# A change to a kernel

A Trainium2 kernel in raw Bass. Each change is traced through the code before it is run; then its result is given, and at the end why.

## The inputs

From the reference program:

~~~python
D_MODEL = 1024
BATCH = 1
SEQ = 128
DEPTH = 1
DEC_BATCH = 1
DEC_SEQ = 512
PAST_LEN = 128
GRID_W = 64
N_HEADS = 8
N_KV_HEADS = 2
GROUP = N_HEADS // N_KV_HEADS
HEAD_DIM = 64
ATTN_WIDTH = N_HEADS * HEAD_DIM
KV_WIDTH = N_KV_HEADS * HEAD_DIM
WINDOW = 128
BLOCK = 128
ROPE_THETA = 10000.0
AXIS_DIM = HEAD_DIM // 2
AXIS_FREQS = AXIS_DIM // 2
CONV_CH = D_MODEL - ATTN_WIDTH
CONV_K = 31
CONV_PAD = CONV_K // 2
IN_WIDTH = ATTN_WIDTH + 2 * KV_WIDTH + 2 * CONV_CH
MIX_WIDTH = ATTN_WIDTH + CONV_CH
N_KEYS = 128
N_EXPERTS = N_KEYS * N_KEYS
PEER_HEADS = 8
PEER_QDIM = 256
PEER_HALF = PEER_QDIM // 2
PEER_TOPK = 16
PEER_TOKEN_BLOCK = 128
EPS = 1e-6
kernel_name = "hybrid_dit_swa_conformer_peer_step"
_drawn_inputs = setup_inputs
def setup_inputs(seed: int = 0) -> dict:
    key = jax.random.key(seed)
    ks = jax.random.split(key, 24)
    f = jnp.float32
    n = lambda k, shape, s: jax.random.normal(k, shape, f) * s
    return {
        "x_prompt": n(ks[0], (BATCH, SEQ, D_MODEL), 1.0),
        "x_sample": n(ks[1], (DEC_BATCH, DEC_SEQ, D_MODEL), 1.0),
        "cache_k": n(ks[2], (DEC_BATCH, DEPTH, PAST_LEN, N_KV_HEADS, HEAD_DIM), 1.0),
        "cache_v": n(ks[3], (DEC_BATCH, DEPTH, PAST_LEN, N_KV_HEADS, HEAD_DIM), 1.0),
        "c": n(ks[4], (DEC_BATCH, D_MODEL), 1.0),
        "c_ctx": n(ks[5], (D_MODEL,), 1.0),
        "norm1": 1.0 + n(ks[6], (DEPTH, D_MODEL), 0.01),
        "norm2": 1.0 + n(ks[7], (DEPTH, D_MODEL), 0.01),
        "w_ada": n(ks[8], (DEPTH, D_MODEL, 6 * D_MODEL), 0.5 * D_MODEL ** -0.5),
        "b_ada": n(ks[9], (DEPTH, 6 * D_MODEL), 0.02),
        "w_in": n(ks[10], (DEPTH, D_MODEL, IN_WIDTH), D_MODEL ** -0.5),
        "w_out": n(ks[11], (DEPTH, MIX_WIDTH, D_MODEL), MIX_WIDTH ** -0.5),
        "q_norm": 1.0 + n(ks[12], (DEPTH, HEAD_DIM), 0.01),
        "k_norm": 1.0 + n(ks[13], (DEPTH, HEAD_DIM), 0.01),
        "attn_sink": n(ks[14], (DEPTH, N_HEADS), 0.5),
        "conv_dw": n(ks[15], (DEPTH, CONV_K, CONV_CH), CONV_K ** -0.5),
        "conv_dw_b": n(ks[16], (DEPTH, CONV_CH), 0.02),
        "conv_ln_g": 1.0 + n(ks[17], (DEPTH, CONV_CH), 0.01),
        "conv_ln_b": n(ks[18], (DEPTH, CONV_CH), 0.02),
        "conv_pw": n(ks[19], (DEPTH, CONV_CH, CONV_CH), CONV_CH ** -0.5),
        "peer_wq": n(ks[20], (DEPTH, D_MODEL, PEER_HEADS * PEER_QDIM), D_MODEL ** -0.5),
        "peer_keys": n(ks[21], (DEPTH, PEER_HEADS, 2, N_KEYS, PEER_HALF), PEER_HALF ** -0.5),
        "peer_u": n(ks[22], (DEPTH, N_EXPERTS, D_MODEL), D_MODEL ** -0.5),
        "peer_v": n(ks[23], (DEPTH, N_EXPERTS, D_MODEL), 1.0),
    }
def setup_inputs(seed=0):
    import zlib
    import numpy as np
    out = dict(_drawn_inputs(seed))
    spreads = {}
    factors = {'cache_k': 3.197,
     'cache_v': 11.356,
     'norm1': 5.718,
     'norm2': 11.131,
     'q_norm': 8.0,
     'k_norm': 5.518,
     'attn_sink': 8.0,
     'conv_dw_b': 4.348,
     'conv_ln_g': 36.58,
     'conv_ln_b': 17.754}
    for name, (base, spread) in spreads.items():
        noise = np.random.default_rng([zlib.crc32(name.encode()), seed]).standard_normal(out[name].shape)
        drawn = base * np.exp(spread * noise) if base else spread * noise
        out[name] = __import__('jax').numpy.asarray(drawn.astype(out[name].dtype))
    for name, factor in factors.items():
        out[name] = (out[name] * factor).astype(out[name].dtype)
    return out
~~~

## The kernel

This version passes the check below. Parts that the changes do not touch are left out, as marked.

~~~python
from contextlib import ExitStack
import concourse.bass as bass
from concourse import mybir
F32 = mybir.dt.float32
F32R = mybir.dt.float32r
BF16 = mybir.dt.bfloat16
U32 = mybir.dt.uint32
ACT = mybir.ActivationFunctionType
ALU = mybir.AluOpType
AX_X = mybir.AxisListType.X
P = 128
D = 1024
DC = D // P
T_L, T_P = 512, 128
N = T_L + T_P
TILES = N // P
TP = TILES - 1
ORDER = (4, 3, 2, 1, 0)
N_GATHER = 2
N_DENSE = TILES - N_GATHER
ND = N_DENSE * P
HEADS, KV, HD = 8, 2, 64
QC = HEADS * HD // P
QK = QC + 1
CC = 4
TAPS, PAD = 31, 15
NY = T_L + PAD + T_P
YP = T_L + PAD
PH = 8
SB = 2 * PH
TOP = 16
SLOTS = PH * TOP
KEYS = 128
EPS = 1e-6
SCALE = HD ** -0.5
MASKED = -1e30
RUNS = [(0, 1, 16), (1, 1, 8), (2, 1, 5), (3, 1, 4), (4, 1, 3), (5, 3, 2), (8, 8, 1)]
CAND = sum(n * w for _, n, w in RUNS)
RING = 4
N_ADA1, N_IN, N_G1, N_PW, N_OUT, N_ADA2, N_WQ, N_G2 = 16, 14, 8, 4, 8, 16, 16, 8
S_ADA1, S_IN, S_G1, S_PW, S_OUT, S_ADA2, S_WQ, S_G2, S_END = 0, 16, 30, 38, 42, 50, 66, 82, 90
V_NORM1, V_NORM2, V_BADA, V_COND, V_QG, V_KG, V_CW, V_CB, V_LG, V_LB, V_SINK = 0, 8, 16, 64, 80, 81, 82, 206, 210, 214, 218
V_END = V_SINK + HEADS
C_ID, C_ROT, C_MASK, C_IOTA, C_SUM, C_SPREAD, C_COS, C_SIN, C_END = 0, 128, 256, 896, 1024, 1074, 1714, 2226, 2738
M_SH1, M_SC1, M_G1, M_SH2, M_SC2, M_G2 = (8 * i for i in range(6))
GSTEPS = SLOTS // 16
SEARCH_STEPS = 5 * SB + 2 * len(RUNS) + 8 * PH + 8
GR = 4
GB = 16
JB = 8
STEPS = KEYS // JB
TG = 32
NG = ND // TG
QUAD = 4
# ... lines 55 to 67 left out
UNITS = attention_units()
def build(nc, x_in, wblk, vecs, consts, kctx, vctx, keys, table, ublk, y_out, o_k, o_v):
    ctx = ExitStack()
    with ctx:
        def sb(name, shape, dt=F32):
            return ctx.enter_context(nc.sbuf_tensor(name, shape, dt))
        def sem(name):
            return ctx.enter_context(nc.semaphore(name))
        x = sb("x", [P, DC, N])
        vec = sb("vec", [P, V_END])
        con = sb("con", [P, C_END])
        ones = sb("ones", [P, P])
        mod = sb("mod", [P, 48, 2])
        gain = sb("gain", [P, 2, 2, DC])
        scond = sb("scond", [P, DC, 2])
# ... lines 83 to 101 left out
        def view(c0, *shape):
            n = 1
            for k in shape:
                n *= k
            flat = slab[:, c0:c0 + n]
            names = "abcd"[:len(shape)]
            if len(shape) == 1:
                return flat
            return flat.rearrange(f"p ({' '.join(names)}) -> p {' '.join(names)}", **dict(zip(names, shape)))
        h = view(0, DC, N)
        ring = view(5120, RING, DC, P)
        keyT = view(9216, SB, P)
        z = view(11264, QK, N)
        GLW = PAD + T_L + PAD + T_P + PAD
        gl = view(14464, CC, GLW)
# ... lines 117 to 121 left out
        rb = view(33776, NY)
        rq = view(34432, N)
        kc = view(35072, P)
        vc = view(35200, P)
        zsq = view(14464, QK, N)
        ga, gg = view(19824, CC, 512), view(23920, CC, 512)
        gap, ggp = view(21872, CC, P), view(25968, CC, P)
        rope = view(17204, 2, 2, 512)
        q = view(11264, SB, N)
        scr = view(28016, SB, P)
        hit = view(28016, 2, TOP, CAND)
# ... lines 133 to 148 left out
        g_dram = nc.dram_tensor("g_dram", [NG, P, KEYS * TG], F32).ap()
        psum = ctx.enter_context(nc.psum_tensor("psum", [P, 8, 512], F32))
        def bank(b, n=1):
            return psum[:, b:b + n, :].rearrange("p a n -> p (a n)")
        ld_vec = sem("ld_vec"); ld_x = sem("ld_x"); ld_con = sem("ld_con"); ones_set = sem("ones_set"); cond_set = sem("cond_set")
        mod_set = sem("mod_set"); blk_done = sem("blk_done"); squares = sem("squares"); sums = sem("sums"); sums_read = sem("sums_read")
        inverse = sem("inverse"); root = sem("root"); scaled = sem("scaled"); h_ready = sem("h_ready"); lin_act = sem("lin_act")
        lin_dve = sem("lin_dve"); spread = sem("spread"); znorm = sem("znorm"); rot_done = sem("rot_done"); rot_read = sem("rot_read")
        qk_ready = sem("qk_ready"); sc_done = sem("sc_done"); sc_read = sem("sc_read"); mx_ready = sem("mx_ready"); ex_done = sem("ex_done")
        p_ready = sem("p_ready"); tp_done = sem("tp_done"); tp_read = sem("tp_read"); pv_done = sem("pv_done"); attn_ready = sem("attn_ready")
        conv_step = sem("conv_step"); centred = sem("centred"); yscaled = sem("yscaled"); y_ready = sem("y_ready"); sk_done = sem("sk_done")
# ... lines 160 to 167 left out
        ring_in = [sem(f"ring_in{i}") for i in range(RING)]
# ... lines 169 to 171 left out
        def V(col, n=1):
            return vec[:, col:col + n]
        ident = con[:, C_ID:C_ID + P]
        lin, stat = (bank(0, 2), bank(2, 2)), bank(4, 2)
# ... lines 176 to 183 left out
        def _(sp):
            def load(blk, n):
                def one(j, i=None):
                    at = blk + j
                    src = wblk[at] if i is None else wblk[bass.ds(i * RING + at, 1)].rearrange("a p c n -> (a p) c n")
                    sp.wait_ge(blk_done, at - RING + 1 if i is None else i * RING + (at - RING + 1))
                    sp.dma_start(ring[:, at % RING], src).then_inc(ring_in[at % RING], 16)
                whole = n // RING
                with sp.Fori(0, whole) as i:
                    for j in range(RING):
                        one(j, i)
                for j in range(whole * RING, n):
                    one(j)
            sp.dma_start(vec[:], vecs).then_inc(ld_vec, 16)
            for j in range(RING):
                sp.dma_start(ring[:, j], wblk[j]).then_inc(ring_in[j], 16)
            sp.dma_start(x[:], x_in).then_inc(ld_x, 16)
            for dst, src in ((con[:], consts), (kc, kctx), (vc, vctx), (keyT, keys)):
                sp.dma_start(dst, src).then_inc(ld_con, 16)
            load(RING, S_END - RING)
            for b in range(NG):
                sp.wait_ge(g_laid, 8 * (b + 1))
                sp.dma_start(g_dram[g_group(b)], gbuf[:, b % 2].rearrange("p k t -> p (k t)")).then_inc(g_out[b % 2], 16)
            for b in range(2):
                sp.wait_ge(g_out[b], 16 * (NG // 2))
# ... lines 209 to 235 left out
        def _(pe):
            def weights(seq, i=None):
                n = 16 * (seq // RING + 1)
                pe.wait_ge(ring_in[seq % RING], n if i is None else i * 16 + n)
                return ring[:, seq % RING]
            def ada(seq, n):
                with pe.Fori(0, n // RING) as i:
                    for j in range(RING):
                        w = weights(seq + j, i)
                        for c in range(DC):
                            last = pe.matmul(psum[:, 7, bass.ds(i * (2 * RING) + 2 * j, 2)], w[:, c, :], scond[:, c, :],
                                             start=(c == 0), stop=(c == DC - 1))
                        last.then_inc(blk_done, 1)
            def both(dst, w, src, l0, p0, start, stop):
                pe.matmul(dst[:, 0:512], w, src[:, l0:l0 + T_L], start=start, stop=stop)
                return pe.matmul(dst[:, 512:N], w, src[:, p0:p0 + T_P], start=start, stop=stop)
            def column_sum(src, chunks, k):
                if k:
                    pe.wait_ge(sums_read, k)
                for c in range(chunks):
                    last = both(stat, ones[:], src[:, c, :], 0, T_L, c == 0, c == chunks - 1)
                last.then_inc(sums, 1)
            def linear(dst, w, src, chunks=DC, p0=T_L):
                for c in range(chunks):
                    last = both(dst, w[:, c, :], src[:, c, :], 0, p0, c == 0, c == chunks - 1)
                last.then_inc(blk_done, 1)
            pe.wait_ge(ones_set, 1)
            pe.wait_ge(cond_set, 1)
            ada(S_ADA1, N_ADA1)
            pe.wait_ge(squares, 1)
            column_sum(h, DC, 0)
            pe.wait_ge(ld_con, 64)
            pe.wait_ge(h_ready, DC)
            for b in range(N_IN):
                if b >= 2:
                    pe.wait_ge(lin_act, b - 1)
                w = weights(S_IN + b)
                if b == 1:
                    for t in range(TILES):
                        for c in range(DC):
                            last = pe.matmul(lin[1][:, t * P:(t + 1) * P], h[:, c, t * P:(t + 1) * P], w[:, c, :],
                                             start=(c == 0), stop=(c == DC - 1))
                    last.then_inc(blk_done, 1)
                else:
                    linear(lin[b % 2], w, h)
                if b == 8:
                    pe.wait_ge(sums_read, 1)
                    for c in range(QK):
                        last = both(stat[0:2 * QK], con[:, C_SUM + 10 * c:C_SUM + 10 * c + 10], zsq[:, c, :], 0, T_L, c == 0, c == QK - 1)
                    last.then_inc(sums, 1)
            pe.wait_ge(mod_set, 1)
            ada(S_G1, N_G1)
            pe.wait_ge(root, 2)
            for c in range(QK):
                pe.wait_ge(sums_read, 2) if c < 1 else pe.wait_ge(znorm, c)
                both(stat, con[0:2 * QK, C_SPREAD + P * c:C_SPREAD + P * (c + 1)], rq[0:2 * QK, :], 0, T_L, True, True).then_inc(spread, 1)
            pe.wait_ge(mod_set, 2)
            for c in range(QK):
                pe.wait_ge(znorm, c + 1)
                if c >= 2:
                    pe.wait_ge(rot_read, c - 1)
                pe.matmul(psum[:, 6 + c % 2, :], con[:, C_ROT:C_ROT + P], z[:, c, 0:T_L], start=True, stop=True).then_inc(rot_done, 1)
            def score(un):
                t, g, spans, _, _ = UNITS[un]
                part = slice(HD * g, HD * g + HD)
                for c in range(QC):
                    k = 4 * un + c
                    if k >= 2:
                        pe.wait_ge(sc_read, k - 1)
                    for at, own, t0, m in spans:
                        kt = z[part, 0, t0 * P:(t0 + m) * P] if own else kc[part, :]
                        last = pe.matmul(psum[:, 6 + c % 2, at * P:(at + m) * P], z[part, 1 + c, t * P:(t + 1) * P], kt, start=True, stop=True)
                    last.then_inc(sc_done, 1)
            def values(un):
                t, g, spans, _, nk = UNITS[un]
                for c in range(QC):
                    k = 4 * un + c
                    pe.wait_ge(p_ready, k + 1)
                    if k >= 2:
                        pe.wait_ge(tp_read, k - 1)
                    for b in range(nk):
                        last = pe.transpose(psum[:, 2 * (k % 2), b * P:(b + 1) * P], sm[:, un % 2, c, b * P:(b + 1) * P], ident)
                    last.then_inc(tp_done, 1)
                pe.wait_ge(tp_read, 4 * un + 4)
                if un >= 2:
                    pe.wait_ge(attn_ready, un - 1)
                kb = 0
                for at, own, t0, m in spans:
                    for j in range(m):
                        v = vtok[:, t0 + j, HD * g:HD * g + HD] if own else vc[:, HD * g:HD * g + HD]
                        last = pe.matmul(psum[HD * g:HD * g + HD, 1 + 2 * (un % 2), :], v, pt[:, un % 2, at + j].rearrange("p h n -> p (h n)"),
                                         start=(kb == 0), stop=(kb == nk - 1))
                        kb += 1
                last.then_inc(pv_done, 1)
            pe.wait_ge(lin_act, N_IN)
            pe.wait_ge(rot_read, QK)
            score(0)
            for un in range(len(UNITS)):
                if un + 1 < len(UNITS):
                    if un + 1 == 2:
                        pe.wait_ge(qk_ready, QK)
                    score(un + 1)
                values(un)
            pe.wait_ge(conv_step, CC * TAPS)
            for k, src in ((2, y), (3, None)):
                pe.wait_ge(znorm, QK)
                if k == 3:
                    pe.wait_ge(sums_read, 3)
                    pe.wait_ge(squares, 2)
                    src = view(0, CC, NY)
                for c in range(CC):
                    pe.matmul(psum[:, 4, :], ones[:], src[:, c, 0:512], start=(c == 0), stop=(c == CC - 1))
                    last = pe.matmul(psum[:, 5, 0:NY - 512], ones[:], src[:, c, 512:NY], start=(c == 0), stop=(c == CC - 1))
                last.then_inc(sums, 1)
            pe.wait_ge(y_ready, CC)
            pe.wait_ge(attn_ready, len(UNITS))
            for b in range(N_PW):
                if b >= 2:
                    pe.wait_ge(lin_act, N_IN + b - 1)
                linear(lin[b % 2], weights(S_PW + b), y, CC, YP)
            pe.wait_ge(lin_act, N_IN + N_PW)
            with pe.Fori(0, N_OUT // RING) as i:
                for j in range(RING):
                    pe.wait_ge(lin_dve, i * RING + (max(j - 1, 0) + 1))
                    linear(lin[j % 2], weights(S_OUT + j, i), mix)
            pe.wait_ge(mod_set, 2)
            ada(S_ADA2, N_ADA2)
            pe.wait_ge(squares, 3)
            column_sum(h, DC, 4)
            pe.wait_ge(h_ready, 2 * DC)
            pe.wait_ge(lin_dve, N_OUT + 1)
            with pe.Fori(0, N_WQ // RING) as i:
                for j in range(RING):
                    pe.wait_ge(lin_act, i * RING + (N_IN + N_PW + max(j - 1, 0)))
                    linear(lin[j % 2], weights(S_WQ + j, i), h)
            pe.wait_ge(lin_act, N_IN + N_PW + N_WQ)
            pe.wait_ge(mod_set, 3)
            ada(S_G2, N_G2)
            pe.wait_ge(mod_set, 4)
            for k, t in enumerate(ORDER):
                if k:
                    pe.wait_ge(sk_read, k)
# ... lines 378 to 446 left out
        def _(act):
            def add_shift(half, col):
                for c in range(DC):
                    act.wait_ge(scaled, DC * half + c + 1)
                    act.activation(h[:, c, 0:T_L], h[:, c, 0:T_L], ACT.Identity, bias=mod[:, col + c, 0:1])
                    act.activation(h[:, c, T_L:N], h[:, c, T_L:N], ACT.Identity, bias=mod[:, col + c, 1:2]).then_inc(h_ready, 1)
            act.wait_ge(ld_vec, 16)
            act.activation(scond[:].rearrange("p c k -> p (c k)"), V(V_COND, 2 * DC), ACT.Silu).then_inc(cond_set, 1)
            act.wait_ge(ld_x, 16)
            act.activation(h, x[:], ACT.Square).then_inc(squares, 1)
            act.wait_ge(inverse, 1)
            act.activation(rb[:, 0:N], rb[:, 0:N], ACT.Sqrt).then_inc(root, 1)
            add_shift(0, M_SH1)
            for b in range(N_IN):
                act.wait_ge(blk_done, S_IN + b + 1)
                src = lin[b % 2][:, 0:N]
                if b == 1:
                    act.copy(vtok.rearrange("p t n -> p (t n)"), src).then_inc(lin_act, 1)
                elif b < 6:
                    c = max(b - 1, 0)
                    act.copy(z[:, c, :], src)
                    act.activation(zsq[:, c, :], src, ACT.Square).then_inc(lin_act, 1)
                else:
                    j = (b - 6) // 2
                    left, right, func = (ga, gap, ACT.Copy) if b % 2 == 0 else (gg, ggp, ACT.Sigmoid)
                    act.activation(left[:, j, :], src[:, 0:T_L], func)
                    act.activation(right[:, j, :], src[:, T_L:N], func).then_inc(lin_act, 1)
            act.wait_ge(inverse, 2)
            act.activation(rq[0:2 * QK, :], rq[0:2 * QK, :], ACT.Sqrt).then_inc(root, 1)
            def exps(un):
                _, _, _, _, nk = UNITS[un]
                act.wait_ge(mx_ready, un + 1)
                b = un % 2
                for c in range(QC):
                    act.activation(sm[:, b, c, 0:nk * P], sm[:, b, c, 0:nk * P], ACT.Exp, bias=nm[:, b, c:c + 1], accum_out=rs[:, b, c:c + 1])
                act.activation(es[:, b, :], sd[:, b, :], ACT.Exp).then_inc(ex_done, 1)
            exps(0)
            for un, (t, g, _, _, nk) in enumerate(UNITS):
                if un + 1 < len(UNITS):
                    exps(un + 1)
                if un >= 2:
                    act.wait_ge(pv_done, un - 1)
                for c in range(QC):
                    k = 4 * un + c
                    act.wait_ge(tp_done, k + 1)
                    act.copy(pt[:, un % 2, 0:nk, c, :], psum[:, 2 * (k % 2), 0:nk * P].rearrange("p (k n) -> p k n", k=nk)).then_inc(tp_read, 1)
                act.wait_ge(pv_done, un + 1)
                act.copy(mix[HD * g:HD * g + HD, 0:QC, t * P:(t + 1) * P],
                         psum[HD * g:HD * g + HD, 1 + 2 * (un % 2), :].rearrange("p (h n) -> p h n", h=QC)).then_inc(attn_ready, 1)
            act.dma_start(o_k, z[:, 0, T_L:N]).then_inc(kv_stored, 16)
            act.dma_start(o_v, vtok[:, TP, :]).then_inc(kv_stored, 16)
            act.wait_ge(centred, CC)
            act.activation(view(0, CC, NY), y, ACT.Square).then_inc(squares, 1)
            act.wait_ge(inverse, 3)
            act.activation(rb, rb, ACT.Sqrt).then_inc(root, 1)
            for c in range(CC):
                act.wait_ge(yscaled, c + 1)
                act.activation(y[:, c, :], y[:, c, :], ACT.Silu, bias=V(V_LB + c), scale=V(V_LG + c)).then_inc(y_ready, 1)
            for b in range(N_PW):
                act.wait_ge(blk_done, S_PW + b + 1)
                act.copy(mix[:, QC + b, :], lin[b % 2][:, 0:N]).then_inc(lin_act, 1)
            act.wait_ge(lin_dve, N_OUT + 1)
            act.activation(h, x[:], ACT.Square).then_inc(squares, 1)
            act.wait_ge(inverse, 4)
# ... lines 511 to 594 left out
        def _(v):
            steps = [0]
            def step(ins):
                steps[0] += 1
                return ins.then_inc(dve_step, 1)
            def settle():
                v.wait_ge(dve_step, steps[0])
            def read_mod(k, seq, n, col):
                v.wait_ge(blk_done, seq + n)
                bias = V(V_BADA + col, n).unsqueeze(2).broadcast_to([P, n, 2])
                v.tensor_tensor(mod[:, col:col + n, :], psum[:, 7, 0:2 * n].rearrange("p (c k) -> p c k", k=2), bias, ALU.add).then_inc(mod_set, 1)
                v.wait_ge(mod_set, k)
            def norm_gain(half, scale_col, norm_col):
                for k in range(2):
                    step(v.scalar_tensor_tensor(out=gain[:, half, k, :], in0=mod[:, scale_col:scale_col + DC, k], scalar=1.0,
                                                in1=V(norm_col, DC), op0=ALU.add, op1=ALU.mult))
                settle()
            def inverse_mean(k, r, src, width):
                v.wait_ge(sums, k)
                v.tensor_scalar(r, src, 1.0 / width, EPS, ALU.mult, ALU.add).then_inc(sums_read, 1)
                v.wait_ge(sums_read, k)
                v.reciprocal(r, r).then_inc(inverse, 1)
            def rms_scale(half, sum_k, root_k):
                inverse_mean(sum_k, rb[:, 0:N], stat[:, 0:N], D)
                v.wait_ge(root, root_k)
                for c in range(DC):
                    v.scalar_tensor_tensor(out=h[:, c, 0:T_L], in0=x[:, c, 0:T_L], scalar=gain[:, half, 0, c:c + 1], in1=rb[:, 0:T_L],
                                           op0=ALU.mult, op1=ALU.mult)
                    v.scalar_tensor_tensor(out=h[:, c, T_L:N], in0=x[:, c, T_L:N], scalar=gain[:, half, 1, c:c + 1], in1=rb[:, T_L:N],
                                           op0=ALU.mult, op1=ALU.mult).then_inc(scaled, 1)
            def taps(k0, k1, pair):
                for k in range(k0, k1):
                    for e in range(2):
                        c = 2 * pair + e
                        src = gl[:, c, k:k + NY]
                        w = V(V_CW + TAPS * c + k)
                        if k == 0:
                            ins = v.tensor_scalar(y[:, c, :], src, w, V(V_CB + c), ALU.mult, ALU.add)
                        else:
                            v.wait_ge(conv_step, 2 * TAPS * pair + 2 * k + e - 1)
                            ins = v.scalar_tensor_tensor(out=y[:, c, :], in0=src, scalar=w, in1=y[:, c, :], op0=ALU.mult, op1=ALU.add)
                        ins.then_inc(conv_step, 1)
            for counter in (lin_dve, dots, row_used):
                v.sem_inc(counter, 1)
            v.wait_ge(ld_vec, 16)
            read_mod(1, S_ADA1, N_ADA1, M_SH1)
            norm_gain(0, M_SC1, V_NORM1)
            v.wait_ge(ld_x, 16)
            rms_scale(0, 1, 1)
            inverse_mean(2, rq[0:2 * QK, :], stat[0:2 * QK, 0:N], HD)
            for c in range(QK):
                v.wait_ge(spread, c + 1)
                v.scalar_tensor_tensor(out=z[:, c, :], in0=z[:, c, :], scalar=V(V_QG if c else V_KG), in1=stat[:, 0:N],
                                       op0=ALU.mult, op1=ALU.mult).then_inc(znorm, 1)
            read_mod(2, S_G1, N_G1, M_G1)
            for c in range(QK):
                v.wait_ge(znorm, c + 1)
                if c >= 2:
                    v.wait_ge(qk_ready, c - 1)
                step(v.tensor_tensor(rope[:, c % 2, 0, :], z[:, c, 0:T_L], con[:, C_COS:C_COS + T_L], ALU.mult))
                v.wait_ge(rot_done, c + 1)
                v.tensor_tensor(rope[:, c % 2, 1, :], psum[:, 6 + c % 2, :], con[:, C_SIN:C_SIN + T_L], ALU.mult).then_inc(rot_read, 1)
                settle()
                v.wait_ge(rot_read, c + 1)
                v.tensor_tensor(z[:, c, 0:T_L], rope[:, c % 2, 0, :], rope[:, c % 2, 1, :], ALU.add).then_inc(qk_ready, 1)
            v.wait_ge(lin_act, N_IN)
            step(v.memset(gl[:, :, 0:PAD], 0.0))
            step(v.memset(gl[:, :, PAD + T_L:2 * PAD + T_L], 0.0))
            step(v.memset(gl[:, :, GLW - PAD:], 0.0))
            step(v.tensor_tensor(gl[:, :, PAD:PAD + T_L], ga, gg, ALU.mult))
            step(v.tensor_tensor(gl[:, :, 2 * PAD + T_L:GLW - PAD], gap, ggp, ALU.mult))
            settle()
            v.wait_ge(qk_ready, QK)
            def mask_and_max(un):
                t, g, _, m0, nk = UNITS[un]
                w, b = nk * P, un % 2
                if un >= 2:
                    v.wait_ge(tp_done, 4 * (un - 1))
                    v.wait_ge(ex_done, un - 1)
                for c in range(QC):
                    v.wait_ge(sc_done, 4 * un + c + 1)
                    v.scalar_tensor_tensor(out=sm[:, b, c, 0:w], in0=psum[:, 6 + c % 2, 0:w], scalar=SCALE,
                                           in1=con[:, C_MASK + m0 * P:C_MASK + m0 * P + w], op0=ALU.mult, op1=ALU.add).then_inc(sc_read, 1)
                v.wait_ge(sc_read, 4 * un + 4)
                step(v.tensor_reduce(mx[:, b, :], sm[:, b, :, 0:w], AX_X, ALU.max))
                settle()
                sink = V(V_SINK + 4 * g, 4)
                step(v.tensor_tensor(mx[:, b, :], mx[:, b, :], sink, ALU.max))
                settle()
                step(v.tensor_scalar(nm[:, b, :], mx[:, b, :], -1.0, None, ALU.mult))
                v.tensor_tensor(sd[:, b, :], sink, mx[:, b, :], ALU.subtract).then_inc(mx_ready, 1)
            def divide(un):
                b, nk = un % 2, UNITS[un][4]
                v.wait_ge(ex_done, un + 1)
                step(v.tensor_tensor(rd[:, b, :], rs[:, b, :], es[:, b, :], ALU.add))
                settle()
                step(v.reciprocal(rd[:, b, :], rd[:, b, :]))
                settle()
                for c in range(QC):
                    v.tensor_scalar(sm[:, b, c, 0:nk * P], sm[:, b, c, 0:nk * P], rd[:, b, c:c + 1], None, ALU.mult).then_inc(p_ready, 1)
            mask_and_max(0)
            n_units = len(UNITS)
            for un in range(n_units):
                if un + 1 < n_units:
                    mask_and_max(un + 1)
                pair, part = divmod(un, n_units // 2)
                taps(part * 7 if part else 0, min(TAPS, 7 * (part + 1)), pair)
                divide(un)
            v.wait_ge(sums, 3)
            v.tensor_scalar(rb, stat[:, 0:NY], 1.0 / (CC * P), None, ALU.mult).then_inc(sums_read, 1)
            v.wait_ge(sums_read, 3)
            v.wait_ge(conv_step, CC * TAPS)
            for c in range(CC):
                v.tensor_tensor(y[:, c, :], y[:, c, :], rb, ALU.subtract).then_inc(centred, 1)
            inverse_mean(4, rb, stat[:, 0:NY], CC * P)
            v.wait_ge(root, 3)
            v.wait_ge(centred, CC)
            for c in range(CC):
                v.tensor_tensor(y[:, c, :], y[:, c, :], rb, ALU.mult).then_inc(yscaled, 1)
            with v.Fori(0, N_OUT // RING) as i:
                for j in range(RING):
                    v.wait_ge(blk_done, i * RING + (S_OUT + j + 1))
                    for k, (c0, c1) in enumerate(((0, T_L), (T_L, N))):
                        xc = x[:, bass.ds(i * RING + j, 1), c0:c1].rearrange("p a n -> p (a n)")
                        g1 = mod[:, bass.ds(i * RING + (M_G1 + j), 1), k:k + 1].rearrange("p a n -> p (a n)")
                        last = v.scalar_tensor_tensor(out=xc, in0=lin[j % 2][:, c0:c1], scalar=g1, in1=xc, op0=ALU.mult, op1=ALU.add)
                    last.then_inc(lin_dve, 1)
            read_mod(3, S_ADA2, N_ADA2, M_SH2)
            norm_gain(1, M_SC2, V_NORM2)
            v.wait_ge(lin_dve, N_OUT + 1)
            rms_scale(1, 5, 4)
            read_mod(4, S_G2, N_G2, M_G2)
            def search(i, KT):
                k = [0]
                b4 = best[:].rearrange("p (h s) k -> p h s k", s=2)
# ... lines 730 to 951 left out
    con = np.zeros((P, C_END), np.float32)
# ... lines 953 to 977 left out
def kernel(x_prompt, x_sample, cache_k, cache_v, c, c_ctx, norm1, norm2, w_ada, b_ada, w_in, w_out, q_norm, k_norm, attn_sink,
# ... lines 979 to 985 left out
    def blocks(w):
        w = np.asarray(w)
        w = w.reshape(w.shape[0] // P, P, w.shape[1] // P, P).transpose(2, 1, 0, 3)
        return np.pad(w, ((0, 0), (0, 0), (0, DC - w.shape[2]), (0, 0)))
    a = {k: np.asarray(v) for k, v in dict(ada=w_ada[0], win=w_in[0], wout=w_out[0], pw=conv_pw[0], wq=peer_wq[0]).items()}
    pairs = np.concatenate([np.r_[h * HD:(h + 1) * HD, (h + 4) * HD:(h + 5) * HD] for h in range(4)])
    qw = HEADS * HD
    kvw = KV * HD
    uw = CC * P
    order = [np.arange(qw, qw + 2 * kvw), pairs]
    for j in range(CC):
        order += [np.arange(qw + 2 * kvw + j * P, qw + 2 * kvw + (j + 1) * P), np.arange(qw + 2 * kvw + uw + j * P, qw + 2 * kvw + uw + (j + 1) * P)]
    ada = blocks(a["ada"])
    wblk = np.concatenate([ada[0:16], blocks(a["win"][:, np.concatenate(order)]), ada[16:24], blocks(a["pw"]),
                           blocks(a["wout"][np.r_[pairs, qw:D]]), ada[24:40], blocks(a["wq"]), ada[40:48]])
    vecs = np.zeros((P, V_END), np.float32)
    def put(col, x):
        x = np.asarray(x)
        vecs[:, col:col + x.shape[1]] = x
# ... lines 1005 to 1008 left out
    put(V_QG, np.tile(np.asarray(q_norm[0]), 2)[:, None])
    put(V_KG, np.tile(np.asarray(k_norm[0]), 2)[:, None])
# ... lines 1011 to 1028 left out
    args = [nc.dram_tensor(n, x.shape, F32, kind="ExternalInput").ap() for n, x in ins.items()]
    args += [nc.dram_tensor(n, x, F32, kind="ExternalOutput").ap() for n, x in outs.items()]
    build(nc, *args)
    got = run_bass_kernel_spmd(nc, [ins], core_ids=[0]).results[0]
    def by_token(y):
        return np.ascontiguousarray(y.transpose(2, 1, 0).reshape(1, y.shape[2], D))
# ... lines 1035 to 1038 left out
~~~

## The check

Each version is built for the chip and then run in the instruction-level simulator with its race detector on. The run must end, and the outputs must be finite and agree with the reference within bounds. A version can fail by a data race, a semaphore race, a deadlock, NaN or inf, wrong values, a read of memory that it has not written, or a refusal by the build. The simulator fills memory that was never written with NaN and refuses most reads of bytes that still belong to an earlier tile. The race detector takes semaphore waits and drains, with what follows from them, as order. Queue order serves between TensorE's matmuls and transposes, except in the row-tile case below; on another engine it does not order a compute instruction's write after an earlier compute instruction's read, whatever the distance. It also counts as data races, when nothing orders them, two engines on one PSUM bank and 32-partition quadrant, reads included; two matmuls from different row tiles of one tiling mode into one bank and quadrant; and two Pool instructions in which different Q7 cores both read or both write the same 16 partitions, the cores being counted from each operand's start partition. A wait on an engine's compute instruction covers its earlier compute instructions. Most reads of SBUF or PSUM bytes last written under another tensor's name are refused, padding included.

## Change 1, to the kernel above

~~~diff
--- before.py
+++ after.py
@@ -37,8 +37,10 @@
 RUNS = [(0, 1, 16), (1, 1, 8), (2, 1, 5), (3, 1, 4), (4, 1, 3), (5, 3, 2), (8, 8, 1)]
 CAND = sum(n * w for _, n, w in RUNS)
 RING = 4
-N_ADA1, N_IN, N_G1, N_PW, N_OUT, N_ADA2, N_WQ, N_G2 = 16, 14, 8, 4, 8, 16, 16, 8
-S_ADA1, S_IN, S_G1, S_PW, S_OUT, S_ADA2, S_WQ, S_G2, S_END = 0, 16, 30, 38, 42, 50, 66, 82, 90
+N_ADA1, N_IN, N_ADA2, N_PW, N_OUT, N_WQ = 16, 14, 32, 4, 8, 16
+S_ADA1, S_IN, S_ADA2, S_PW, S_OUT, S_WQ, S_END = 0, 16, 30, 62, 66, 74, 90
+ADA_G = 4
+IN_K, IN_V = 2 * CC, 2 * CC + 1
 V_NORM1, V_NORM2, V_BADA, V_COND, V_QG, V_KG, V_CW, V_CB, V_LG, V_LB, V_SINK = 0, 8, 16, 64, 80, 81, 82, 206, 210, 214, 218
 V_END = V_SINK + HEADS
 C_ID, C_ROT, C_MASK, C_IOTA, C_SUM, C_SPREAD, C_COS, C_SIN, C_END = 0, 128, 256, 896, 1024, 1074, 1714, 2226, 2738
@@ -123,10 +125,11 @@
         rq = view(34432, N)
         kc = view(35072, P)
         vc = view(35200, P)
-        zsq = view(14464, QK, N)
+        zsq = view(28016, QK, N)
         ga, gg = view(19824, CC, 512), view(23920, CC, 512)
         gap, ggp = view(21872, CC, P), view(25968, CC, P)
-        rope = view(17204, 2, 2, 512)
+        rope = view(28016, 2, 2, 512)
+        modrow = (view(19824, 4, ADA_G * P), view(3072, 2, ADA_G * P))
         q = view(11264, SB, N)
         scr = view(28016, SB, P)
         hit = view(28016, 2, TOP, CAND)
@@ -151,7 +154,7 @@
         def bank(b, n=1):
             return psum[:, b:b + n, :].rearrange("p a n -> p (a n)")
         ld_vec = sem("ld_vec"); ld_x = sem("ld_x"); ld_con = sem("ld_con"); ones_set = sem("ones_set"); cond_set = sem("cond_set")
-        mod_set = sem("mod_set"); blk_done = sem("blk_done"); squares = sem("squares"); sums = sem("sums"); sums_read = sem("sums_read")
+        mod_set = sem("mod_set"); ada_rows = sem("ada_rows"); row_copied = sem("row_copied"); ada_tp = sem("ada_tp"); blk_done = sem("blk_done"); squares = sem("squares"); sums = sem("sums"); sums_read = sem("sums_read")
         inverse = sem("inverse"); root = sem("root"); scaled = sem("scaled"); h_ready = sem("h_ready"); lin_act = sem("lin_act")
         lin_dve = sem("lin_dve"); spread = sem("spread"); znorm = sem("znorm"); rot_done = sem("rot_done"); rot_read = sem("rot_read")
         qk_ready = sem("qk_ready"); sc_done = sem("sc_done"); sc_read = sem("sc_read"); mx_ready = sem("mx_ready"); ex_done = sem("ex_done")
@@ -195,9 +198,11 @@
                 for j in range(whole * RING, n):
                     one(j)
             sp.dma_start(vec[:], vecs).then_inc(ld_vec, 16)
-            for j in range(RING):
+            for j in range(2):
                 sp.dma_start(ring[:, j], wblk[j]).then_inc(ring_in[j], 16)
             sp.dma_start(x[:], x_in).then_inc(ld_x, 16)
+            for j in range(2, RING):
+                sp.dma_start(ring[:, j], wblk[j]).then_inc(ring_in[j], 16)
             for dst, src in ((con[:], consts), (kc, kctx), (vc, vctx), (keyT, keys)):
                 sp.dma_start(dst, src).then_inc(ld_con, 16)
             load(RING, S_END - RING)
@@ -238,14 +243,18 @@
                 n = 16 * (seq // RING + 1)
                 pe.wait_ge(ring_in[seq % RING], n if i is None else i * 16 + n)
                 return ring[:, seq % RING]
-            def ada(seq, n):
-                with pe.Fori(0, n // RING) as i:
-                    for j in range(RING):
-                        w = weights(seq + j, i)
-                        for c in range(DC):
-                            last = pe.matmul(psum[:, 7, bass.ds(i * (2 * RING) + 2 * j, 2)], w[:, c, :], scond[:, c, :],
-                                             start=(c == 0), stop=(c == DC - 1))
-                        last.then_inc(blk_done, 1)
+            def ada(seq, b):
+                for j in range(ADA_G):
+                    w = weights(seq + j)
+                    for c in range(DC):
+                        last = pe.matmul(psum[0:2, b, j * P:(j + 1) * P], scond[:, c, :], w[:, c, :], start=(c == 0), stop=(c == DC - 1))
+                    last.then_inc(blk_done, 1)
+                pe.sem_inc(ada_rows, 1)
+            def ada_turn(rows_, b, g):
+                for j in range(ADA_G):
+                    col = 2 * (ADA_G * g + j)
+                    last = pe.transpose(psum[:, b, col:col + 2], rows_[0:2, j * P:(j + 1) * P], con[0:2, C_ID:C_ID + 2])
+                return last
             def both(dst, w, src, l0, p0, start, stop):
                 pe.matmul(dst[:, 0:512], w, src[:, l0:l0 + T_L], start=start, stop=stop)
                 return pe.matmul(dst[:, 512:N], w, src[:, p0:p0 + T_P], start=start, stop=stop)
@@ -261,35 +270,40 @@
                 last.then_inc(blk_done, 1)
             pe.wait_ge(ones_set, 1)
             pe.wait_ge(cond_set, 1)
-            ada(S_ADA1, N_ADA1)
-            pe.wait_ge(squares, 1)
-            column_sum(h, DC, 0)
+            groups1 = N_ADA1 // ADA_G
+            for g in range(groups1):
+                if g == groups1 // 2:
+                    pe.wait_ge(squares, 1)
+                    column_sum(h, DC, 0)
+                ada(S_ADA1 + ADA_G * g, g)
             pe.wait_ge(ld_con, 64)
+            pe.wait_ge(row_copied, groups1)
+            for g in range(groups1):
+                last = ada_turn(modrow[0][:, g], 7, g)
+            last.then_inc(ada_tp, 1)
             pe.wait_ge(h_ready, DC)
             for b in range(N_IN):
                 if b >= 2:
                     pe.wait_ge(lin_act, b - 1)
                 w = weights(S_IN + b)
-                if b == 1:
+                if b == IN_V:
                     for t in range(TILES):
                         for c in range(DC):
-                            last = pe.matmul(lin[1][:, t * P:(t + 1) * P], h[:, c, t * P:(t + 1) * P], w[:, c, :],
+                            last = pe.matmul(lin[b % 2][:, t * P:(t + 1) * P], h[:, c, t * P:(t + 1) * P], w[:, c, :],
                                              start=(c == 0), stop=(c == DC - 1))
                     last.then_inc(blk_done, 1)
                 else:
                     linear(lin[b % 2], w, h)
-                if b == 8:
-                    pe.wait_ge(sums_read, 1)
-                    for c in range(QK):
-                        last = both(stat[0:2 * QK], con[:, C_SUM + 10 * c:C_SUM + 10 * c + 10], zsq[:, c, :], 0, T_L, c == 0, c == QK - 1)
-                    last.then_inc(sums, 1)
-            pe.wait_ge(mod_set, 1)
-            ada(S_G1, N_G1)
+            pe.wait_ge(lin_act, N_IN)
+            pe.wait_ge(sums_read, 1)
+            for c in range(QK):
+                last = both(stat[0:2 * QK], con[:, C_SUM + 10 * c:C_SUM + 10 * c + 10], zsq[:, c, :], 0, T_L, c == 0, c == QK - 1)
+            last.then_inc(sums, 1)
             pe.wait_ge(root, 2)
             for c in range(QK):
                 pe.wait_ge(sums_read, 2) if c < 1 else pe.wait_ge(znorm, c)
                 both(stat, con[0:2 * QK, C_SPREAD + P * c:C_SPREAD + P * (c + 1)], rq[0:2 * QK, :], 0, T_L, True, True).then_inc(spread, 1)
-            pe.wait_ge(mod_set, 2)
+            pe.wait_ge(mod_set, 1)
             for c in range(QK):
                 pe.wait_ge(znorm, c + 1)
                 if c >= 2:
@@ -327,26 +341,35 @@
                                          start=(kb == 0), stop=(kb == nk - 1))
                         kb += 1
                 last.then_inc(pv_done, 1)
-            pe.wait_ge(lin_act, N_IN)
+            def conv_sum(src):
+                for c in range(CC):
+                    pe.matmul(psum[:, 4, :], ones[:], src[:, c, 0:512], start=(c == 0), stop=(c == CC - 1))
+                    last = pe.matmul(psum[:, 5, 0:NY - 512], ones[:], src[:, c, 512:NY], start=(c == 0), stop=(c == CC - 1))
+                last.then_inc(sums, 1)
+            pe.wait_ge(znorm, QK)
+            pe.wait_ge(conv_step, CC * TAPS)
+            conv_sum(y)
             pe.wait_ge(rot_read, QK)
             score(0)
+            pe.wait_ge(sums_read, 3)
+            pe.wait_ge(squares, 2)
+            conv_sum(view(0, CC, NY))
+            groups2 = N_ADA2 // ADA_G
             for un in range(len(UNITS)):
                 if un + 1 < len(UNITS):
                     if un + 1 == 2:
                         pe.wait_ge(qk_ready, QK)
                     score(un + 1)
+                if un >= 2:
+                    pe.wait_ge(row_copied, groups1 + un - 1)
+                    last = ada_turn(modrow[1][:, un % 2], 5, un - 2)
+                if un == 1:
+                    pe.wait_ge(sums_read, 4)
+                if 1 <= un <= groups2:
+                    ada(S_ADA2 + ADA_G * (un - 1), 4)
                 values(un)
-            pe.wait_ge(conv_step, CC * TAPS)
-            for k, src in ((2, y), (3, None)):
-                pe.wait_ge(znorm, QK)
-                if k == 3:
-                    pe.wait_ge(sums_read, 3)
-                    pe.wait_ge(squares, 2)
-                    src = view(0, CC, NY)
-                for c in range(CC):
-                    pe.matmul(psum[:, 4, :], ones[:], src[:, c, 0:512], start=(c == 0), stop=(c == CC - 1))
-                    last = pe.matmul(psum[:, 5, 0:NY - 512], ones[:], src[:, c, 512:NY], start=(c == 0), stop=(c == CC - 1))
-                last.then_inc(sums, 1)
+            assert len(UNITS) == groups2 + 2
+            last.then_inc(ada_tp, 1)
             pe.wait_ge(y_ready, CC)
             pe.wait_ge(attn_ready, len(UNITS))
             for b in range(N_PW):
@@ -359,7 +382,6 @@
                     pe.wait_ge(lin_dve, i * RING + (max(j - 1, 0) + 1))
                     linear(lin[j % 2], weights(S_OUT + j, i), mix)
             pe.wait_ge(mod_set, 2)
-            ada(S_ADA2, N_ADA2)
             pe.wait_ge(squares, 3)
             column_sum(h, DC, 4)
             pe.wait_ge(h_ready, 2 * DC)
@@ -369,9 +391,6 @@
                     pe.wait_ge(lin_act, i * RING + (N_IN + N_PW + max(j - 1, 0)))
                     linear(lin[j % 2], weights(S_WQ + j, i), h)
             pe.wait_ge(lin_act, N_IN + N_PW + N_WQ)
-            pe.wait_ge(mod_set, 3)
-            ada(S_G2, N_G2)
-            pe.wait_ge(mod_set, 4)
             for k, t in enumerate(ORDER):
                 if k:
                     pe.wait_ge(sk_read, k)
@@ -454,23 +473,29 @@
             act.activation(scond[:].rearrange("p c k -> p (c k)"), V(V_COND, 2 * DC), ACT.Silu).then_inc(cond_set, 1)
             act.wait_ge(ld_x, 16)
             act.activation(h, x[:], ACT.Square).then_inc(squares, 1)
-            act.wait_ge(inverse, 1)
-            act.activation(rb[:, 0:N], rb[:, 0:N], ACT.Sqrt).then_inc(root, 1)
+            def copy_rows(n, dst, b):
+                act.wait_ge(ada_rows, n)
+                act.copy(dst[0:2, :], psum[0:2, b, :]).then_inc(row_copied, 1)
+            groups1 = N_ADA1 // ADA_G
+            for g in range(groups1):
+                if g == groups1 // 2:
+                    act.wait_ge(inverse, 1)
+                    act.activation(rb[:, 0:N], rb[:, 0:N], ACT.Sqrt).then_inc(root, 1)
+                copy_rows(g + 1, modrow[0][:, g], g)
             add_shift(0, M_SH1)
             for b in range(N_IN):
                 act.wait_ge(blk_done, S_IN + b + 1)
                 src = lin[b % 2][:, 0:N]
-                if b == 1:
+                if b == IN_V:
                     act.copy(vtok.rearrange("p t n -> p (t n)"), src).then_inc(lin_act, 1)
-                elif b < 6:
-                    c = max(b - 1, 0)
+                elif b >= IN_K:
+                    c = max(b - IN_V, 0)
                     act.copy(z[:, c, :], src)
                     act.activation(zsq[:, c, :], src, ACT.Square).then_inc(lin_act, 1)
                 else:
-                    j = (b - 6) // 2
                     left, right, func = (ga, gap, ACT.Copy) if b % 2 == 0 else (gg, ggp, ACT.Sigmoid)
-                    act.activation(left[:, j, :], src[:, 0:T_L], func)
-                    act.activation(right[:, j, :], src[:, T_L:N], func).then_inc(lin_act, 1)
+                    act.activation(left[:, b // 2, :], src[:, 0:T_L], func)
+                    act.activation(right[:, b // 2, :], src[:, T_L:N], func).then_inc(lin_act, 1)
             act.wait_ge(inverse, 2)
             act.activation(rq[0:2 * QK, :], rq[0:2 * QK, :], ACT.Sqrt).then_inc(root, 1)
             def exps(un):
@@ -480,10 +505,19 @@
                 for c in range(QC):
                     act.activation(sm[:, b, c, 0:nk * P], sm[:, b, c, 0:nk * P], ACT.Exp, bias=nm[:, b, c:c + 1], accum_out=rs[:, b, c:c + 1])
                 act.activation(es[:, b, :], sd[:, b, :], ACT.Exp).then_inc(ex_done, 1)
+            act.wait_ge(centred, CC)
+            act.activation(view(0, CC, NY), y, ACT.Square).then_inc(squares, 1)
             exps(0)
+            act.wait_ge(inverse, 3)
+            act.activation(rb, rb, ACT.Sqrt).then_inc(root, 1)
+            for c in range(CC):
+                act.wait_ge(yscaled, c + 1)
+                act.activation(y[:, c, :], y[:, c, :], ACT.Silu, bias=V(V_LB + c), scale=V(V_LG + c)).then_inc(y_ready, 1)
             for un, (t, g, _, _, nk) in enumerate(UNITS):
                 if un + 1 < len(UNITS):
                     exps(un + 1)
+                if 1 <= un <= N_ADA2 // ADA_G:
+                    copy_rows(groups1 + un, modrow[1][:, (un - 1) % 2], 4)
                 if un >= 2:
                     act.wait_ge(pv_done, un - 1)
                 for c in range(QC):
@@ -495,13 +529,6 @@
                          psum[HD * g:HD * g + HD, 1 + 2 * (un % 2), :].rearrange("p (h n) -> p h n", h=QC)).then_inc(attn_ready, 1)
             act.dma_start(o_k, z[:, 0, T_L:N]).then_inc(kv_stored, 16)
             act.dma_start(o_v, vtok[:, TP, :]).then_inc(kv_stored, 16)
-            act.wait_ge(centred, CC)
-            act.activation(view(0, CC, NY), y, ACT.Square).then_inc(squares, 1)
-            act.wait_ge(inverse, 3)
-            act.activation(rb, rb, ACT.Sqrt).then_inc(root, 1)
-            for c in range(CC):
-                act.wait_ge(yscaled, c + 1)
-                act.activation(y[:, c, :], y[:, c, :], ACT.Silu, bias=V(V_LB + c), scale=V(V_LG + c)).then_inc(y_ready, 1)
             for b in range(N_PW):
                 act.wait_ge(blk_done, S_PW + b + 1)
                 act.copy(mix[:, QC + b, :], lin[b % 2][:, 0:N]).then_inc(lin_act, 1)
@@ -599,10 +626,10 @@
                 return ins.then_inc(dve_step, 1)
             def settle():
                 v.wait_ge(dve_step, steps[0])
-            def read_mod(k, seq, n, col):
-                v.wait_ge(blk_done, seq + n)
+            def read_mod(k, b, n, col):
+                v.wait_ge(ada_tp, k)
                 bias = V(V_BADA + col, n).unsqueeze(2).broadcast_to([P, n, 2])
-                v.tensor_tensor(mod[:, col:col + n, :], psum[:, 7, 0:2 * n].rearrange("p (c k) -> p c k", k=2), bias, ALU.add).then_inc(mod_set, 1)
+                v.tensor_tensor(mod[:, col:col + n, :], psum[:, b, 0:2 * n].rearrange("p (c k) -> p c k", k=2), bias, ALU.add).then_inc(mod_set, 1)
                 v.wait_ge(mod_set, k)
             def norm_gain(half, scale_col, norm_col):
                 for k in range(2):
@@ -614,8 +641,7 @@
                 v.tensor_scalar(r, src, 1.0 / width, EPS, ALU.mult, ALU.add).then_inc(sums_read, 1)
                 v.wait_ge(sums_read, k)
                 v.reciprocal(r, r).then_inc(inverse, 1)
-            def rms_scale(half, sum_k, root_k):
-                inverse_mean(sum_k, rb[:, 0:N], stat[:, 0:N], D)
+            def rms_scale(half, root_k):
                 v.wait_ge(root, root_k)
                 for c in range(DC):
                     v.scalar_tensor_tensor(out=h[:, c, 0:T_L], in0=x[:, c, 0:T_L], scalar=gain[:, half, 0, c:c + 1], in1=rb[:, 0:T_L],
@@ -637,16 +663,26 @@
             for counter in (lin_dve, dots, row_used):
                 v.sem_inc(counter, 1)
             v.wait_ge(ld_vec, 16)
-            read_mod(1, S_ADA1, N_ADA1, M_SH1)
+            v.wait_ge(ld_x, 16)
+            inverse_mean(1, rb[:, 0:N], stat[:, 0:N], D)
+            read_mod(1, 7, N_ADA1, M_SH1)
             norm_gain(0, M_SC1, V_NORM1)
-            v.wait_ge(ld_x, 16)
-            rms_scale(0, 1, 1)
+            rms_scale(0, 1)
+            step(v.memset(gl[:, :, 0:PAD], 0.0))
+            step(v.memset(gl[:, :, PAD + T_L:2 * PAD + T_L], 0.0))
+            step(v.memset(gl[:, :, GLW - PAD:], 0.0))
+            for pair in range(CC // 2):
+                two = slice(2 * pair, 2 * pair + 2)
+                v.wait_ge(lin_act, 4 * (pair + 1))
+                step(v.tensor_tensor(gl[:, two, PAD:PAD + T_L], ga[:, two], gg[:, two], ALU.mult))
+                step(v.tensor_tensor(gl[:, two, 2 * PAD + T_L:GLW - PAD], gap[:, two], ggp[:, two], ALU.mult))
+                settle()
+                taps(0, TAPS, pair)
             inverse_mean(2, rq[0:2 * QK, :], stat[0:2 * QK, 0:N], HD)
             for c in range(QK):
                 v.wait_ge(spread, c + 1)
                 v.scalar_tensor_tensor(out=z[:, c, :], in0=z[:, c, :], scalar=V(V_QG if c else V_KG), in1=stat[:, 0:N],
                                        op0=ALU.mult, op1=ALU.mult).then_inc(znorm, 1)
-            read_mod(2, S_G1, N_G1, M_G1)
             for c in range(QK):
                 v.wait_ge(znorm, c + 1)
                 if c >= 2:
@@ -657,14 +693,6 @@
                 settle()
                 v.wait_ge(rot_read, c + 1)
                 v.tensor_tensor(z[:, c, 0:T_L], rope[:, c % 2, 0, :], rope[:, c % 2, 1, :], ALU.add).then_inc(qk_ready, 1)
-            v.wait_ge(lin_act, N_IN)
-            step(v.memset(gl[:, :, 0:PAD], 0.0))
-            step(v.memset(gl[:, :, PAD + T_L:2 * PAD + T_L], 0.0))
-            step(v.memset(gl[:, :, GLW - PAD:], 0.0))
-            step(v.tensor_tensor(gl[:, :, PAD:PAD + T_L], ga, gg, ALU.mult))
-            step(v.tensor_tensor(gl[:, :, 2 * PAD + T_L:GLW - PAD], gap, ggp, ALU.mult))
-            settle()
-            v.wait_ge(qk_ready, QK)
             def mask_and_max(un):
                 t, g, _, m0, nk = UNITS[un]
                 w, b = nk * P, un % 2
@@ -692,25 +720,25 @@
                 settle()
                 for c in range(QC):
                     v.tensor_scalar(sm[:, b, c, 0:nk * P], sm[:, b, c, 0:nk * P], rd[:, b, c:c + 1], None, ALU.mult).then_inc(p_ready, 1)
-            mask_and_max(0)
-            n_units = len(UNITS)
-            for un in range(n_units):
-                if un + 1 < n_units:
-                    mask_and_max(un + 1)
-                pair, part = divmod(un, n_units // 2)
-                taps(part * 7 if part else 0, min(TAPS, 7 * (part + 1)), pair)
-                divide(un)
             v.wait_ge(sums, 3)
             v.tensor_scalar(rb, stat[:, 0:NY], 1.0 / (CC * P), None, ALU.mult).then_inc(sums_read, 1)
             v.wait_ge(sums_read, 3)
             v.wait_ge(conv_step, CC * TAPS)
             for c in range(CC):
                 v.tensor_tensor(y[:, c, :], y[:, c, :], rb, ALU.subtract).then_inc(centred, 1)
+            v.wait_ge(qk_ready, QK)
+            mask_and_max(0)
             inverse_mean(4, rb, stat[:, 0:NY], CC * P)
             v.wait_ge(root, 3)
             v.wait_ge(centred, CC)
             for c in range(CC):
                 v.tensor_tensor(y[:, c, :], y[:, c, :], rb, ALU.mult).then_inc(yscaled, 1)
+            for un in range(len(UNITS)):
+                if un + 1 < len(UNITS):
+                    mask_and_max(un + 1)
+                divide(un)
+            read_mod(2, 5, N_ADA2, M_G1)
+            norm_gain(1, M_SC2, V_NORM2)
             with v.Fori(0, N_OUT // RING) as i:
                 for j in range(RING):
                     v.wait_ge(blk_done, i * RING + (S_OUT + j + 1))
@@ -719,11 +747,9 @@
                         g1 = mod[:, bass.ds(i * RING + (M_G1 + j), 1), k:k + 1].rearrange("p a n -> p (a n)")
                         last = v.scalar_tensor_tensor(out=xc, in0=lin[j % 2][:, c0:c1], scalar=g1, in1=xc, op0=ALU.mult, op1=ALU.add)
                     last.then_inc(lin_dve, 1)
-            read_mod(3, S_ADA2, N_ADA2, M_SH2)
-            norm_gain(1, M_SC2, V_NORM2)
             v.wait_ge(lin_dve, N_OUT + 1)
-            rms_scale(1, 5, 4)
-            read_mod(4, S_G2, N_G2, M_G2)
+            inverse_mean(5, rb[:, 0:N], stat[:, 0:N], D)
+            rms_scale(1, 4)
             def search(i, KT):
                 k = [0]
                 b4 = best[:].rearrange("p (h s) k -> p h s k", s=2)
@@ -992,12 +1018,13 @@
     qw = HEADS * HD
     kvw = KV * HD
     uw = CC * P
-    order = [np.arange(qw, qw + 2 * kvw), pairs]
+    order = []
     for j in range(CC):
         order += [np.arange(qw + 2 * kvw + j * P, qw + 2 * kvw + (j + 1) * P), np.arange(qw + 2 * kvw + uw + j * P, qw + 2 * kvw + uw + (j + 1) * P)]
+    order += [np.arange(qw, qw + 2 * kvw), pairs]
     ada = blocks(a["ada"])
-    wblk = np.concatenate([ada[0:16], blocks(a["win"][:, np.concatenate(order)]), ada[16:24], blocks(a["pw"]),
-                           blocks(a["wout"][np.r_[pairs, qw:D]]), ada[24:40], blocks(a["wq"]), ada[40:48]])
+    wblk = np.concatenate([ada[:N_ADA1], blocks(a["win"][:, np.concatenate(order)]), ada[N_ADA1:], blocks(a["pw"]),
+                           blocks(a["wout"][np.r_[pairs, qw:D]]), blocks(a["wq"])])
     vecs = np.zeros((P, V_END), np.float32)
     def put(col, x):
         x = np.asarray(x)
~~~

### Trace

1. Hunks in order.
- Constants: `N_ADA2` 32; starts 0, 16, 30, 62, 66, 74, end 90; `ADA_G` 4, `IN_K` 8, `IN_V` 9.
- Views: `zsq` and `rope` move to 28016; new `modrow[0]` at 19824 (4×512), `modrow[1]` at 3072 (2×512).
- New semaphores `ada_rows`, `row_copied`, `ada_tp`.
- SP: the `x` load moves between ring slots 1 and 2.
- PE: `ada` writes `psum[0:2, b, j*P:(j+1)*P]` with `scond` stationary and ends in `pe.sem_inc(ada_rows, 1)`; new `ada_turn` transposes; first groups use banks 0..3, turned into bank 7; conv blocks come first in the input projection; `conv_sum` moves ahead of attention; second ada goes to bank 4, turned into bank 5.
- ACT: `copy_rows`, new block order, conv norm moved up.
- DVE: `read_mod` waits on `ada_tp`; `gl` and `taps` move up; `inverse_mean` leaves `rms_scale`.
- Host: block order of `wblk`.

2. Block counts. 16+14+32+4+8+16 = 90 = `S_END`. `ada` has 48 blocks: 16 first, 32 later. `S_ADA2` = 30 and `S_PW` = 62 give `62 % 4 = 2`, and `weights` uses `seq % RING` throughout. PE consumes blocks in the order ada1, in, ada2, pw, out, wq, which matches `wblk`. `blk_done` still rises once per block. The counts agree.

3. Start-up, looking for a cycle. PE runs groups 0 and 1, waits `squares` ≥ 1 (ACT's Square after `ld_x`), runs `column_sum` into banks 4, 5, then groups 2 and 3. ACT runs Silu, Square, `copy_rows(1)`, `copy_rows(2)`, waits `inverse` ≥ 1, Sqrt, `copy_rows(3)`, `copy_rows(4)`. DVE's `inverse_mean(1)` waits `sums` ≥ 1, which PE gives before group 2. SP issues `x` before any `blk_done` wait. PE waits `row_copied` ≥ 4, then turns. No cycle forms in this stretch.

4. Operands. `psum[0:2, b, ...]` with stationary `scond[:, c, :]` [128, 2] and moving [128, 128] is a legal shape. Four groups j = 0..3 share one bank and quadrant 0. Each finishes its eight matmuls before the next `start=True`, and the Trainium skill, PSUM — Partial Sum Buffer, states that such a start clears the written-bits and leaves the data. The transposes take a [2, 128] fp32 input, a [2, 2] identity and a [128, 2] output at columns 0..31 of bank 7. Each overwrites its own columns. Nothing here is refused by a printed rule.

5. The signal for the first row copy. Does `ada_rows` order ACT's read after the matmuls?
- Writer: `last = pe.matmul(psum[0:2, b, j * P:(j + 1) * P], ...)`, then `last.then_inc(blk_done, 1)`, then `pe.sem_inc(ada_rows, 1)`.
- Reader: `act.wait_ge(ada_rows, n)`, then `act.copy(dst[0:2, :], psum[0:2, b, :])`.
- The increment of `ada_rows` is not attached to a matmul. It is a semaphore operation standing alone on the queue. The Trainium skill, PSUM — Partial Sum Buffer, states that such operations run on the sequencer, which waits only for earlier instructions to be dispatched, not completed. It shows a matmul followed by a detached increment and a PSUM read as unsafe.
- No drain stands between the last matmul and `sem_inc`.

6. Does another chain close it for g = 0? ACT's waits before `copy_rows(1, modrow[0][:, 0], 0)` are `ld_vec`, `ld_x` and `ada_rows` ≥ 1. None is a completion of a PE instruction. PE's own waits before the `sem_inc` are `ones_set`, `cond_set` and `ring_in[0..3]` ≥ 16. `ring_in` for blocks 0..3 comes from loads issued with no `blk_done` wait. ACT does not wait on `blk_done` until the input projection. So the matmuls into bank 0, quadrant 0, and ACT's read of `psum[0:2, 0, :]` have no semaphore or drain between them. This is a TensorE write against a ScalarE read on the same bytes, bank and quadrant: a data race, at the first `copy_rows`.

7. Later groups. For g = 1, blocks 4..7 load after `blk_done` ≥ 1..4, which proves only group 0 complete; bank 1 stays uncovered. For g = 2 ACT has seen `inverse` ≥ 1, which follows `sums` ≥ 1 and covers groups 0 and 1, not the group 2 matmuls issued later. For g = 3, block 15 loads after `blk_done` ≥ 12, again one group short. The eight bank 4 copies in the attention loop repeat the pattern: `copy_rows(groups1 + un, ...)` follows `exps(un + 1)`, whose chain reaches `score(un + 1)`, issued before `ada`. Every copy carries the same gap.

8. Is it a semaphore race instead? `ada_rows` has one incrementer, in PE program order, and the waits 1..12 each match one increment. The counting is unambiguous; the missing order is between memory accesses.

9. Remaining places, briefly.
- `modrow[0]` 19824..21872 equals `ga`. PE's transposes read it and give `ada_tp` 1; ACT writes `ga` after `blk_done` ≥ 17, from later PE matmuls, which covers them.
- `lin[0]`, `lin[1]` (banks 0..3) are rewritten after `row_copied` ≥ 4.
- `rope` overlays `zsq`; PE's reads end at `sums` 2, which DVE waits on first.
- `gl` 14464..17204 no longer collides with `zsq`; `lin_act` ≥ 4 and ≥ 8 cover `ga`, `gg` pairs.
- Bank 7 is rewritten by the rotation after `mod_set` ≥ 1.
- Bank 4 reuse: at un = 2, `row_copied` ≥ 5 precedes the next `ada`; at un = 1, `sums_read` ≥ 4 frees banks 4 and 5.
- `modrow[1]` slot: group 0 is written at ACT un = 1 to slot 0 and read at PE un = 2 from slot 0. It is rewritten at ACT un = 3, after the `tp_done` waits of un = 2, which cover that turn.
- `modrow[1]` 3072..4096 lies past `view(0, CC, NY)`, which ends at 4×655 = 2620. The place of `mix`, `y`, `sm` and `vtok` is in lines left out, so overlap with them cannot be tested.
- `last.then_inc(ada_tp, 1)` lands on the un = 9 transpose, provided `attention_units`, left out, gives ten units for the assert. `divmod(un, n_units // 2)` with five parts of 7 taps covering 31 fits ten.
- `pe.wait_ge(mod_set, 2)` matches the two remaining increments. Waits on `mod_set` in the left-out lines cannot be checked.

10. Weighing. The unordered pair of steps 5 and 6 does not depend on the schedule and sits at the first PSUM read of the kernel, ahead of any fault the unseen lines could hold. Between two engines the check counts only semaphore waits and drains, with what follows from them, as order, and the detached increment marks no matmul complete. The forecast is a data race between `ada`'s matmuls into bank 0 and ACT's copy in `copy_rows`.

Verdict before the run: it fails with a data race (chance of passing: 7 in 100).

### Result

The version read memory that it had not written, or went out of bounds.

~~~text
RuntimeError: Attempt to read data for psum tensor psum (id: 1) accessed memory that's partially uninitialized
~~~

## Trying a fix

Steps 5 to 7 found this: the detached `pe.sem_inc(ada_rows, 1)` lets `copy_rows` read `psum[0:2, b, :]` too early. "Partially uninitialized" `psum` fits a bank that `ada` is still filling. Both uses need a completion; `blk_done`, attached to each block's last matmul, already supplies it.

~~~diff
--- before.py
+++ after.py
@@ -250,5 +250,4 @@
                         last = pe.matmul(psum[0:2, b, j * P:(j + 1) * P], scond[:, c, :], w[:, c, :], start=(c == 0), stop=(c == DC - 1))
                     last.then_inc(blk_done, 1)
-                pe.sem_inc(ada_rows, 1)
             def ada_turn(rows_, b, g):
                 for j in range(ADA_G):
@@ -475,5 +474,5 @@
             act.activation(h, x[:], ACT.Square).then_inc(squares, 1)
             def copy_rows(n, dst, b):
-                act.wait_ge(ada_rows, n)
+                act.wait_ge(blk_done, n)
                 act.copy(dst[0:2, :], psum[0:2, b, :]).then_inc(row_copied, 1)
             groups1 = N_ADA1 // ADA_G
@@ -482,5 +481,5 @@
                     act.wait_ge(inverse, 1)
                     act.activation(rb[:, 0:N], rb[:, 0:N], ACT.Sqrt).then_inc(root, 1)
-                copy_rows(g + 1, modrow[0][:, g], g)
+                copy_rows(S_ADA1 + ADA_G * (g + 1), modrow[0][:, g], g)
             add_shift(0, M_SH1)
             for b in range(N_IN):
@@ -518,5 +517,5 @@
                     exps(un + 1)
                 if 1 <= un <= N_ADA2 // ADA_G:
-                    copy_rows(groups1 + un, modrow[1][:, (un - 1) % 2], 4)
+                    copy_rows(S_ADA2 + ADA_G * un, modrow[1][:, (un - 1) % 2], 4)
                 if un >= 2:
                     act.wait_ge(pv_done, un - 1)
~~~

The copies now wait for `blk_done` 4, 8, 12, 16 and then 34 to 62 in steps of 4, the counts after each group's last matmul. PE alone raises that count, in order, and issues each group before anything that needs its copy, so no new cycle appears. The first fault stopped the run early, so a later one may have been hidden: the places of `mix`, `sm` and `pt` and the left-out waits on `mod_set` are unseen. A pass is likely. Chance of passing: 83 in 100.

The patched version passed the check.

The run confirms that the copies read complete rows once they wait on `blk_done`; the patched version was not run on a chip. The patch cures the fault: each count ends at the group's last matmul, so no needed overlap is given up and the change stays whole. The two call sites of `copy_rows` were not tested apart. `ada_rows` is still declared, but no printed line uses it. The try's remark on `mix`, `sm`, `pt` and waits on `mod_set` concerns left-out lines.

## Why change 1 failed

The Trainium skill, PSUM — Partial Sum Buffer, gives the deciding rule: completion is signalled by an increment on the matmul itself or on a drain, not by a semaphore operation that follows it. Before the change `read_mod` was protected by `v.wait_ge(blk_done, seq + n)`, a count raised by matmuls.

By the printed code nothing writes banks 0..3 before `ada`, so an early copy there meets columns never written. Bank 4 is filled earlier by `column_sum`, so its copies would not give this message, though they had the same gap.

A chip could be harmed too, by that page: a copy of stale or partial sums, or a bank collision (not run).

The trace in hindsight. Steps 5 and 6 found the cause; the forecast missed only how the failure would be reported. Step 6 concluded "a data race, at the first `copy_rows`", and step 10 took that class into the verdict. No step asked what bank 0 held if the reader ran early. The printed PE code shows `ada` as the first writer of banks 0..3, and the check lists a read of unwritten memory as a failure of its own.

To carry over. When a change signals matmul results by a standalone `sem_inc`, treat the reader as released at dispatch unless a drain or a wait that covers the matmul stands before the `sem_inc`, or an increment on the matmul, on a later matmul or on a drain also orders the reader, then check whether anything wrote those PSUM bytes earlier. If nothing did, the simulator may stop on an unwritten read before it reports a race.
